# A change to a kernel

A Trainium2 kernel in Tile. Each change is traced through the code before it is run; then its result is given, and at the end why.

## The inputs

From the reference program:

~~~python
D_MODEL = 1024
BATCH = 1
SEQ = 256
DEPTH = 2
PL_DIM = 256
EPS = 1e-6
A_WIDTH = 512
A_GROUPS = 8
CONV_W = 3
SB_HEADS = 8
SB_HEAD_DIM = 64
SB_WIDTH = SB_HEADS * SB_HEAD_DIM
Q_BLOCK = 128
IN_EVEN = 3 * A_WIDTH + 3 * SB_WIDTH
MIX_EVEN = A_WIDTH + SB_WIDTH
C_WIDTH = 2048
C_GROUPS = 8
C_GROUP_DIM = C_WIDTH // C_GROUPS
CHUNK = 128
N_GROUPS = 4
EXP_PER_GROUP = 8
N_EXPERTS = N_GROUPS * EXP_PER_GROUP
TOP_K = 2
D_EXPERT = 256
N_EVEN = (DEPTH + 1) // 2
N_ODD = DEPTH // 2
kernel_name = "hybrid_conv_stickbreak_gmlp_hmoe"
_drawn_inputs = setup_inputs
def setup_inputs(seed: int = 0) -> dict:
    key = jax.random.key(seed)
    ks = jax.random.split(key, 24)
    D = D_MODEL
    return {
        "x": _nrm(ks[0], (BATCH, SEQ, D), 1.0),
        "p": _nrm(ks[1], (DEPTH, BATCH, SEQ, PL_DIM), 1.0),
        "norm_mix": _gain(ks[2], (DEPTH, D)),
        "norm_ffn": _gain(ks[3], (DEPTH, D)),
        "norm_pl": _gain(ks[4], (DEPTH, D)),
        "final_norm": _gain(ks[5], (D,)),
        "w_in_even": _nrm(ks[6], (N_EVEN, D, IN_EVEN), D ** -0.5),
        "conv_w_even": _nrm(ks[7], (N_EVEN, CONV_W, A_WIDTH), CONV_W ** -0.5),
        "w_out_even": _nrm(ks[8], (N_EVEN, MIX_EVEN, D), MIX_EVEN ** -0.5),
        "w_in_odd": _nrm(ks[9], (N_ODD, D, 2 * C_WIDTH), D ** -0.5),
        "g_v_odd": _gain(ks[10], (N_ODD, C_WIDTH)),
        "w_s_odd": _nrm(ks[11], (N_ODD, C_GROUPS, CHUNK, CHUNK), CHUNK ** -0.5),
        "b_s_odd": 1.0 + _nrm(ks[12], (N_ODD, C_GROUPS, CHUNK), 0.02),
        "w_out_odd": _nrm(ks[13], (N_ODD, C_WIDTH, D), C_WIDTH ** -0.5),
        "router_c": _nrm(ks[14], (DEPTH, D, N_GROUPS), D ** -0.5),
        "router_c_b": _nrm(ks[15], (DEPTH, N_GROUPS), 0.01),
        "router_f": _nrm(ks[16], (DEPTH, D, N_EXPERTS), D ** -0.5),
        "router_f_b": _nrm(ks[17], (DEPTH, N_EXPERTS), 0.01),
        "moe_w1": _nrm(ks[18], (DEPTH, N_EXPERTS, D, D_EXPERT), D ** -0.5),
        "moe_w3": _nrm(ks[19], (DEPTH, N_EXPERTS, D, D_EXPERT), D ** -0.5),
        "moe_w2": _nrm(ks[20], (DEPTH, N_EXPERTS, D_EXPERT, D), D_EXPERT ** -0.5),
        "w_pe": _nrm(ks[21], (DEPTH, PL_DIM, D), PL_DIM ** -0.5),
        "w_pg": _nrm(ks[22], (DEPTH, D, D), D ** -0.5),
    }
def setup_inputs(seed=0):
    import zlib
    import numpy as np
    out = dict(_drawn_inputs(seed))
    spreads = {}
    factors = {'norm_pl': 34.405,
     'final_norm': 7.271,
     'g_v_odd': 25.588,
     'b_s_odd': 17.959,
     'router_c_b': 24.66,
     'router_f_b': 3.669}
    for name, (base, spread) in spreads.items():
        noise = np.random.default_rng([zlib.crc32(name.encode()), seed]).standard_normal(out[name].shape)
        drawn = base * np.exp(spread * noise) if base else spread * noise
        out[name] = __import__('jax').numpy.asarray(drawn.astype(out[name].dtype))
    for name, factor in factors.items():
        out[name] = (out[name] * factor).astype(out[name].dtype)
    return out
~~~

## The kernel

This version passes the check below. Parts that the changes do not touch are left out, as marked.

~~~python
from contextlib import ExitStack
import concourse.bass as bass
import concourse.tile as tile
from concourse import mybir
from concourse.bass import ds
F32 = mybir.dt.float32
F32R = mybir.dt.float32r
BF16 = mybir.dt.bfloat16
I32 = mybir.dt.int32
AF = mybir.ActivationFunctionType
ALU = mybir.AluOpType
AX = mybir.AxisListType
P = 128
T = 256
D = 1024
KD = 8
EPS = 1e-6
NG = 4
EPG = 8
NQ = 8
CAP = 32
NE = 32
DE = 256
HEADS = 8
NEG = -1.0e30
BUFS = 25
SPARE = 1
HOLD = (9, 2, 9, 8, 8, 6, 8, 2)
MOE_HOLD = (1, 5, 10, 6, 1, 1, 0)
UP_PIECES = 2
DOWN_PIECES = 2
MIX_PIECES = 1
AHEAD = 2
OVER_AT = 5
REST_AT = 3
WARM = 28
GAP_WARM = 40
PE_AT = 4
ALIGN = 64
FFN_C, PL_C, MIX_C, NCOL = 28, 44, 60, 68
EVEN_ENG = "aadaad"
def body(tc, x, p, norm_mix, norm_ffn, norm_pl, final_norm,
# ... lines 43 to 49 left out
    cp = ctx.enter_context(tc.tile_pool(name="cp", bufs=1))
    rawp = ctx.enter_context(tc.tile_pool(name="rawp", bufs=BUFS))
    ap_ = ctx.enter_context(tc.tile_pool(name="actp", bufs=2))
    sp_ = ctx.enter_context(tc.tile_pool(name="smallp", bufs=2))
    pp = ctx.enter_context(tc.tile_pool(name="pp", bufs=2, space=bass.MemoryType.PSUM))
    def f(a):
        return a.bitcast(F32)
    def psum(name, tag="mm", dt=F32):
        n = 1024 if tag == "y" else 512
        return pp.tile([P, n], dt, name=name, tag=tag)
    def big(name, shape, dt=F32):
        return rawp.tile(shape, dt, name=name, tag="raw")
# ... lines 62 to 64 left out
    def carve(name, *widths):
        t, o, views = big(name, [P, 2048]), 0, []
        for w in widths:
            views.append(t[:, o:o + w])
            o += w
        return views
    def act(name, shape, dt=F32):
        tag = act_tag.get(name, name)
        return ap_.tile(shape, dt, name=name, tag=tag, bufs=2 if tag in twice else 1)
    pairs = ("gts", "ss", "rstd", "msq")
    def small(name, shape, dt=F32):
        return sp_.tile(shape, dt, name=name, tag=name, bufs=2 if name in pairs else 1)
    loads, units = [], []
    pos = {"load": 0, "split": 0, "take": 0, "hold": HOLD[0]}
    raws = {}
    done = {}
    def add_unit(srcs, eng="a", pieces=None, col=None):
        loads.append(srcs)
        width = sum(src.shape[1] * src.shape[2] for src, _ in srcs)
        units.append((width, eng, pieces or max(MIX_PIECES, len(srcs)), col))
    def emit_loads():
        while (pos["load"] < len(loads)
               and len(raws) + 2 * len(done) + 1 + SPARE + pos["hold"] <= BUFS):
            i = pos["load"]
            raw = rawp.tile([P, 2048], F32, name="raw", tag="raw")
            for src, o in loads[i]:
                a, b = src.shape[1], src.shape[2]
                nc.sync.dma_start(raw[:, o:o + a * b].rearrange("p (a b) -> p a b", b=b), src)
            raws[i] = raw
            pos["load"] += 1
    def split_pieces(i, apart=False):
        width, eng, pieces, col = units[i]
        wh = rawp.tile([P, 2048], F32R, name="wh", tag="raw")
        wl = rawp.tile([P, 2048], F32R, name="wl", tag="raw")
        raw = raws.pop(i)
        done[i] = (wh, wl)
        def hi(j):
            c = slice(j * width // pieces, (j + 1) * width // pieces)
            if col is not None:
                nc.scalar.activation(wh[:, c], raw[:, c], AF.Copy, scale=cols[:, col + j:col + j + 1])
            elif eng == "a":
                nc.scalar.copy(wh[:, c], raw[:, c])
            else:
                nc.vector.tensor_copy(wh[:, c], raw[:, c])
        def lo(j):
            c = slice(j * width // pieces, (j + 1) * width // pieces)
            if col is not None:
                nc.vector.scalar_tensor_tensor(wl[:, c], raw[:, c], cols[:, col + j:col + j + 1],
                                               f(wh[:, c]), op0=ALU.mult, op1=ALU.subtract)
            else:
                nc.vector.tensor_tensor(wl[:, c], raw[:, c], f(wh[:, c]), op=ALU.subtract)
        def piece(j):
            hi(j)
            lo(j)
        if apart:
            return [(lambda j=j: hi(j), lambda j=j: lo(j)) for j in range(pieces)]
        return [lambda j=j: piece(j) for j in range(pieces)]
    def ahead(n=None, between=None):
# ... lines 123 to 133 left out
        if between is not None:
            between()
    def take(b, defer=False, keep=False):
        i = pos["take"]
        ahead(1 if defer else AHEAD + 1)
        pos["take"] += 1
        if not keep:
            for j in [j for j in done if j < i]:
                done.pop(j)
            emit_loads()
        return [w[:, 0:units[i][0]].rearrange("p (a b) -> p a b", b=b) for w in done[i]]
    def take_raw(n, b):
        first = pos["take"]
        pos["take"] += n
        pos["split"] = max(pos["split"], pos["take"])
        for j in [j for j in done if j < first]:
            done.pop(j)
        return first, [raws[first + i].rearrange("p (a b) -> p a b", b=b) for i in range(n)]
    def drop_raw(first, n):
        for i in range(first, first + n):
            raws.pop(i)
        emit_loads()
    def col_chunk(w, c0, parts=1, **kw):
        v = w[:, c0:c0 + 256].rearrange("(k p) n -> p k n", p=P)
        n = KD // parts
        add_unit([(v[:, i * n:(i + 1) * n, :], i * n * 256) for i in range(parts)],
                 **kw)
    def row_chunks(w, c0, col=None):
        v = w[:, c0:c0 + 512].rearrange("(k p) n -> p k n", p=P)
        for k0 in (0, 4):
            add_unit([(v[:, k0:k0 + 4, :], 0)], pieces=None if col is None else 4,
                     col=None if col is None else col + k0)
    def out_chunk(w, kt, **kw):
        add_unit([(w.rearrange("(k p) n -> p k n", p=P)[:, kt:kt + 2, :], 0)], **kw)
    def pe_unit(li):
        add_unit([(w_pe[li].rearrange("(p j) n -> p j n", j=2), 0)], pieces=2)
    def moe_units(li):
        def four(w, q, k):
            for e in range(4 * q, 4 * q + 4):
                add_unit([(w[li, e].rearrange("(p k) n -> p k n", k=k), 0)], None)
        for q in range(NQ):
            four(moe_w1, q, KD)
            if q > 0:
                four(moe_w2, q - 1, 2)
            if q == PE_AT:
                pe_unit(li)
            four(moe_w3, q, KD)
        four(moe_w2, NQ - 1, 2)
# ... lines 182 to 189 left out
    EVEN_ORDER = [4, 0, 6, 2]
    for i, kt in enumerate(EVEN_ORDER):
        out_chunk(wo, kt)
    def layer_units(li):
        moe_units(li)
        for c0 in (0, 512):
            row_chunks(w_pg[li], c0, PL_C + 8 * li)
# ... lines 197 to 206 left out
    def mm3(ps, xs, ws, start, stop, between=None):
        n = len(xs)
        seq = ([(x[0], w[0]) for x, w in zip(xs, ws)] + [(x[1], w[0]) for x, w in zip(xs, ws)]
               + [(x[0], w[1]) for x, w in zip(xs, ws)])
        for i, (x, w) in enumerate(seq):
            nc.tensor.matmul(ps, x, w, start=start and i == 0, stop=stop and i == 3 * n - 1)
            if i == 2 * n - 1 and between is not None:
                between()
    h = cp.tile([P, 2, D], F32, name="h")
# ... lines 216 to 221 left out
    ones_b = cp.tile([P, P], BF16, name="ones_b")
    nc.vector.memset(ones_b, 1.0)
    mhalf = cp.tile([P, 2], F32, name="mhalf")
# ... lines 225 to 231 left out
    ident = cp.tile([P, P], F32, name="ident")
    nc.vector.tensor_scalar(ident, jp, 0.0, None, op0=ALU.is_equal)
    ident_b = cp.tile([P, P], BF16, name="ident_b")
    nc.vector.tensor_copy(ident_b, ident)
    negmask = cp.tile([P, P], BF16, name="negmask")
    nc.vector.tensor_scalar(negmask, jp, 0.0, NEG, op0=ALU.is_le, op1=ALU.mult)
    upper_b = cp.tile([P, P], BF16, name="upper_b")
    nc.vector.tensor_scalar(upper_b, jp, 0.0, None, op0=ALU.is_gt)
    slots = cp.tile([P, CAP], F32, name="slots")
    nc.gpsimd.iota(slots, pattern=[[1, CAP]], base=-1000, channel_multiplier=0,
                   allow_small_or_imprecise_dtypes=True)
    own = cp.tile([P, 2, EPG], F32, name="own")
# ... lines 244 to 248 left out
    thr = cp.tile([P, 8, 8], F32, name="thr")
# ... lines 250 to 255 left out
    gffn = cp.tile([P, 2, KD], F32, name="gffn")
    nc.gpsimd.dma_start(gffn, norm_ffn.rearrange("l (p k) -> p l k", k=KD))
    cp.tile([P, ALIGN // 4], F32, name="pad")
    nc.gpsimd.dma_start(rows[0:12, :], conv_w_even[0].rearrange("i (j c) -> (i j) c", c=P))
    nc.gpsimd.dma_start(rows[12:28, :], g_v_odd[0].rearrange("(j c) -> j c", c=P))
    gcols = cp.tile([P, 8], F32, name="gcols")
    cols = cp.tile([P, NCOL], F32, name="cols")
    conv_c, gv_c = 0, 12
    def make_cols(dst, src, n, warm=0):
        tpc = psum("tpc", "tp")
        for _ in range(warm):
            nc.tensor.matmul(tpc[:, 128:256], ones_b, ones_b, start=True, stop=True)
        nc.tensor.transpose(tpc[:, 0:n], src, ident[0:n, 0:n])
        nc.vector.tensor_copy(dst, tpc[:, 0:n])
    def router_operands(li):
        wr = cp.tile([P, KD, 36], F32, name=f"wr{li}", tag="wr")
        nc.gpsimd.dma_start(wr[:, :, 0:NG], router_c[li].rearrange("(k p) n -> p k n", p=P))
        nc.gpsimd.dma_start(wr[:, :, NG:36], router_f[li].rearrange("(k p) n -> p k n", p=P))
        br = cp.tile([P, 36], F32, name=f"br{li}", tag="br", bufs=2)
        nc.gpsimd.dma_start(br[:, 0:NG], router_c_b[li:li + 1, :].to_broadcast([P, NG]))
        nc.gpsimd.dma_start(br[:, NG:36], router_f_b[li:li + 1, :].to_broadcast([P, NE]))
        return wr, br
    class Norm:
        def __init__(self):
            self.ss = small("ss", [P, 2, 2])
            self.r = None
        def square(self, tt, n):
            c = slice(n * 512, (n + 1) * 512)
            junk = act("junk", [P, 512], BF16)
            nc.scalar.activation(junk, h[:, tt, c], AF.Square, scale=1.0 / 32.0,
                                 accum_out=self.ss[:, tt, n:n + 1])
        def rstd(self, tts=(0, 1)):
            if self.r is None:
                self.r = small("rstd", [P, 2])
            s = slice(tts[0], tts[-1] + 1)
            rstd_of(self.r[:, s], self.ss[:, s, 0], self.ss[:, s, 1])
            return self.r
        def rows(self):
            ps = psum("rb", "tp")
            for tt in range(2):
                nc.tensor.transpose(ps[:, tt * P:(tt + 1) * P],
                                    self.r[:, tt:tt + 1].to_broadcast([P, P]), ident)
            rb = act("rbc", [P, T])
            nc.vector.tensor_copy(rb, ps[:, 0:T])
            return rb
    def rstd_of(r, a, b):
        e = small("msq", [P, 2])[:, 0:a.shape[1]]
        nc.vector.scalar_tensor_tensor(e, a, EPS, b, op0=ALU.add, op1=ALU.add)
        nc.gpsimd.tensor_tensor(r, e, mhalf[:, 0:a.shape[1]], op=ALU.pow)
    def turned(tt, n):
        tp = psum("tp", "tp")
        for j in range(4):
            k = 4 * n + j
            nc.tensor.transpose(tp[:, j * P:(j + 1) * P], h[:, tt, k * P:(k + 1) * P], ident)
        return tp.rearrange("p (k t) -> p k t", t=P)
    def turn(tt, n, hi, lo, col=None):
        tv = turned(tt, n)
        dh = hi[:, 4 * n:4 * n + 4, tt * P:(tt + 1) * P]
        if col is not None:
            xt = big("xt", [P, 4, P])
            g = cols[:, col + 4 * n:col + 4 * n + 4].unsqueeze(2).to_broadcast([P, 4, P])
            nc.vector.tensor_tensor(xt, tv, g, op=ALU.mult)
            tv = xt
        nc.scalar.copy(dh, tv)
        dl = lo[:, 4 * n:4 * n + 4, tt * P:(tt + 1) * P]
        def low():
            nc.vector.tensor_tensor(dl, tv, f(dh), op=ALU.subtract)
        return low
    def proj_cols(xH, xL, first=False):
        wh, wl = take(256)
        ps = psum("pc")
# ... lines 327 to 340 left out
        return ps.rearrange("p (c t) -> p c t", t=T)
    def proj_rows(xH, xL, tag="mm", hook=None, mid=None):
        pss = [psum("pr", tag)[:, 0:512] for _ in range(2)]
        for i in range(2):
            ahead()
            wh, wl = take(512, True)
            for tt in range(2):
                rows_part(pss[tt], xH, xL, wh, wl, i, tt, slice(0, 512),
                          hook if i == 0 and tt == 1 else None)
                if i == 0 and tt == 0 and mid is not None:
                    mid()
        return pss
    def rows_part(ps, xH, xL, wh, wl, i, tt, c, between=None):
        s = slice(tt * P, (tt + 1) * P)
        mm3(ps, [(xH[:, 4 * i + k, s], xL[:, 4 * i + k, s]) for k in range(4)],
            [(wh[:, k, c], wl[:, k, c]) for k in range(4)], i == 0, i == 1, between)
    def out_acc(ps, ys, first, last, after=None, more=0):
        ahead(1 if last else AHEAD + 1 + more)
        wh, wl = take(D, True)
        for n in range(2):
            c = slice(n * 512, (n + 1) * 512)
            for tt in range(2):
                s = slice(tt * P, (tt + 1) * P)
                mm3(ps[tt][:, c], [(yH[:, s], yL[:, s]) for yH, yL in ys],
                    [(wh[:, j, c], wl[:, j, c]) for j in range(2)], first, last)
                if after is not None:
                    after(tt, n)
    def add_h(ps, tt, n):
        c = slice(n * 512, (n + 1) * 512)
        nc.vector.tensor_tensor(h[:, tt, c], h[:, tt, c], ps, op=ALU.add)
    def turn_plain(tt, n, hT):
        tv = turned(tt, n)
        nc.scalar.copy(hT[:, 4 * n:4 * n + 4, tt * P:(tt + 1) * P], tv)
    hk = h.rearrange("t a (p k) -> t a k p", k=KD)
    def finish_mixer(li, ops, ys, nxt, wr):
        pos["hold"] = MOE_HOLD[0]
        g = cols[:, FFN_C + 8 * li:FFN_C + 8 * li + 8].unsqueeze(2).to_broadcast([P, KD, 36])
# ... lines 378 to 380 left out
        def logits(tt, n):
            for k in range(4 * n, 4 * n + 4):
                nc.tensor.matmul(lps[:, tt * 64:tt * 64 + 36], hT[:, k, tt * P:(tt + 1) * P],
                                 wr[:, k, :], start=(tt == 0 and k == 0), stop=True,
                                 skip_group_check=True)
        def after(tt, n):
            add_h(ops[tt][:, n * 512:(n + 1) * 512], tt, n)
            if n == 0 or tt == 0:
                nxt.square(tt, n)
            if (tt, n) == (0, 1):
                turn_plain(0, 0, hT)
                turn_plain(1, 0, hT)
# ... lines 393 to 402 left out
        for tt in range(2):
# ... lines 404 to 411 left out
    def bt(a):
        return a.unsqueeze(1).to_broadcast([P, 2, T])
    def even_mixer(norm, late_loads):
        xH = big("xTH", [P, KD, T], F32R)
        xL = big("xTL", [P, KD, T], F32R)
# ... lines 417 to 420 left out
        for tt in range(2):
# ... lines 422 to 424 left out
        first = split_pieces(0, apart=True)
        pos["split"] = 1
        def view(a):
            return a.rearrange("p (a t) -> p a t", t=P)
# ... lines 429 to 449 left out
        ps = proj_cols(xH, xL, first=True)
# ... lines 451 to 454 left out
        ps = proj_cols(xH, xL)
# ... lines 456 to 466 left out
        for tt in range(2):
# ... lines 468 to 471 left out
        sx = [rawp.tile([P, 2048], F32R, name="spx", tag="raw") for _ in range(2)]
# ... lines 473 to 475 left out
        def att_z(hp):
            z = pp.tile([P, 2, 512], F32, name="z", tag="y")
# ... lines 478 to 507 left out
        def att_sum(hp):
            z = zs[hp]
            for i in range(2):
                for x in xs[hp]:
                    nc.tensor.matmul(z[:, i, 0:384], negtri, x[:, i], start=False, stop=True,
                                     skip_group_check=True)
                for x in xs[hp]:
                    nc.tensor.matmul(z[:, i, 128:256], negones, x[:, i, 256:384], start=False,
                                     stop=True, skip_group_check=True)
            nc.scalar.activation(sps[hp], z[:, :, 0:384], AF.Exp)
        def att_av(hp):
            aT = sps[hp]
            yb = psum("yb", "tp")[:, 0:T]
            for tt, c in ((0, slice(0, T)), (1, slice(P, T))):
                for i in range(2):
                    vs = slice(hp * P + i * 64, hp * P + (i + 1) * 64)
                    nc.tensor.matmul(yb[i * 64:(i + 1) * 64, c], v[:, tt, vs],
                                     aT[:, i, c.start + 128 * tt:c.stop + 128 * tt],
                                     start=(tt == 0), stop=True, skip_group_check=tt == 1)
            nc.scalar.copy(yH[:, 4 + hp, :], yb)
            nc.vector.tensor_tensor(yL[:, 4 + hp, :], yb, f(yH[:, 4 + hp, :]), op=ALU.subtract)
        def conv(gps, i):
            nc.vector.tensor_tensor(zc, gps, hs, op=ALU.mult)
            acc = hs
# ... lines 532 to 541 left out
            return acc
        def conv_out(bps, acc, i):
            nc.vector.tensor_tensor(acc, bps, acc, op=ALU.mult)
            nc.scalar.copy(yH[:, 2 * i:2 * i + 2, :], acc)
            nc.vector.tensor_tensor(yL[:, 2 * i:2 * i + 2, :], acc, f(yH[:, 2 * i:2 * i + 2, :]),
                                    op=ALU.subtract)
# ... lines 548 to 566 left out
        nxt = Norm()
# ... lines 568 to 573 left out
        return nxt, lps, xc
    def odd_mixer(norm, xH, xL, w_sT, b_bc, make_w_sT, wr, hook):
        rb = None
        pos["hold"] = HOLD[6]
# ... lines 578 to 596 left out
        def proj_u(n):
            ups = proj_cols(xH, xL)
            u, gt = ug[:, n % 2, 0], ug[:, n % 2, 1]
            nc.vector.tensor_tensor(u, ups, bt(rb), op=ALU.mult)
            nc.scalar.activation(u, u, AF.Gelu_apprx_tanh)
            return u, gt
# ... lines 603 to 635 left out
        nxt = Norm()
# ... lines 637 to 652 left out
    def turn_p(ptok):
        pHL = big("pHL", [P, 2, 2, T], F32R)
        pH, pL = pHL[:, 0], pHL[:, 1]
        for tt in range(2):
            tp = psum("tp", "tp")
            for k in range(2):
                nc.tensor.transpose(tp[:, k * P:(k + 1) * P], ptok[:, tt, k::2], ident)
            tv = tp[:, 0:256].rearrange("p (k t) -> p k t", t=P)
            dh = pH[:, :, tt * P:(tt + 1) * P]
            nc.scalar.copy(dh, tv)
            nc.vector.tensor_tensor(pL[:, :, tt * P:(tt + 1) * P], tv, f(dh), op=ALU.subtract)
        return pH, pL
    def embed(pT, wpe, pe, n, tt):
        pH, pL = pT
        wh, wl = wpe
        s = slice(tt * P, (tt + 1) * P)
        ps = psum("peps", "tp")
        mm3(ps, [(pH[:, j, s], pL[:, j, s]) for j in range(2)],
            [(wh[:, j, n * 512:(n + 1) * 512], wl[:, j, n * 512:(n + 1) * 512])
             for j in range(2)], True, True)
        nc.scalar.copy(pe[:, tt, n * 512:(n + 1) * 512], ps)
    def moe(li, norm, lps, xc, br):
        r = norm.r
        lg = small("lg", [P, 2, 36])
        def bc(a, n):
            return a.unsqueeze(2).to_broadcast([P, 2, n])
        def rank_in(vals, n, tagp):
            d = act(tagp + "d", [P, 2, n, n])
            nc.vector.tensor_tensor(d, vals.unsqueeze(2).to_broadcast([P, 2, n, n]),
                                    vals.unsqueeze(3).to_broadcast([P, 2, n, n]), op=ALU.subtract)
            nc.vector.tensor_tensor(d, d, thr[:, 0:n, 0:n].unsqueeze(1).to_broadcast([P, 2, n, n]),
                                    op=ALU.is_gt)
            rk = small(tagp + "r", [P, 2, n])
            nc.vector.tensor_reduce(rk, d, axis=AX.X, op=ALU.add)
            return rk
        def by_expert(a, b):
            return (a.unsqueeze(2).to_broadcast([P, 2, NG, EPG]),
                    b.unsqueeze(3).to_broadcast([P, 2, NG, EPG]))
        rps = psum("rps", "mm")
        for tt in range(2):
# ... lines 693 to 695 left out
        G = small("G", [P, 2, NG])
# ... lines 697 to 704 left out
        for tt in range(2):
            nc.vector.scalar_tensor_tensor(Mb[:, tt], rk[:, tt].unsqueeze(1).to_broadcast([P, NG, EPG]),
                                           1.5, G[:, tt].unsqueeze(2).to_broadcast([P, NG, EPG]),
                                           op0=ALU.is_lt, op1=ALU.mult)
        Mf = Mb.rearrange("p a g e -> p a (g e)")
        for tt in range(2):
            o = rps[:, NE * tt:NE * tt + NE]
            for a in range(tt + 1):
                nc.tensor.matmul(o, ones_b if a < tt else upper_b, Mf[:, a, :],
                                 start=(tt == 0), stop=True, skip_group_check=True)
        for a in range(2):
            nc.tensor.matmul(rps[:, 64:64 + NE], ones_b, Mf[:, a, :], start=False,
                             stop=True, skip_group_check=True)
        rank = rps[:, 0:64].rearrange("p (a e) -> p a e", a=2)
        place = small("place", [P, 2, NE])
        nc.vector.scalar_tensor_tensor(place, Mf, -1000.0, rank, op0=ALU.mult, op1=ALU.add)
        S, xg = {}, {}
        def select(g):
            S[g] = act("S", [P, 2, EPG, CAP])
            for tt in range(2):
                nc.vector.tensor_tensor(
                    S[g][:, tt], place[:, tt, g * EPG:(g + 1) * EPG].unsqueeze(2).to_broadcast(
                        [P, EPG, CAP]),
                    slots.unsqueeze(1).to_broadcast([P, EPG, CAP]), op=ALU.is_equal)
            S[g] = S[g].rearrange("p a e s -> p a (e s)")
        def gather(g, k0, n, tag, c0=0, c1=256):
            if k0 == 0 and c0 == 0:
                xg[g] = big("xg", [P, KD, 256])
            m = c1 - c0
            src = xc if g == 0 and c0 == 0 else hk
            ps = psum("gat", tag)[:, 0:n * m].rearrange("p (k t) -> p k t", t=m)
            for tt in range(2):
                for k in range(n):
                    nc.tensor.matmul(ps[:, k], src[:, tt, k0 + k, :], S[g][:, tt, c0:c1],
                                     start=(tt == 0 and k * m % 512 == 0), stop=True,
                                     skip_group_check=True)
            nc.vector.tensor_tensor(xg[g][:, k0:k0 + n, c0:c1], ps,
                                    gffn[:, li, k0:k0 + n].unsqueeze(2).to_broadcast([P, n, m]),
                                    op=ALU.mult)
        select(0)
# ... lines 745 to 747 left out
        emit_loads()
        mc, m1 = small("mc", [P, 2]), small("m1", [P, 2])
        nc.vector.tensor_reduce(mc, lc, axis=AX.X, op=ALU.max)
        nc.vector.tensor_reduce(m1, lsel, axis=AX.X, op=ALU.max)
        ec = small("ec", [P, 2, NG])
        nc.vector.tensor_tensor(ec, lc, bc(mc, NG), op=ALU.subtract)
        nc.scalar.activation(ec, ec, AF.Exp)
        nc.vector.tensor_tensor(lsel, lsel, bc(m1, EPG), op=ALU.subtract)
        nc.scalar.activation(lsel, lsel, AF.Exp)
        nc.scalar.activation(small("warm", [P, 1]), mhalf[:, 0:1], AF.Silu)
        nc.vector.scalar_tensor_tensor(lsel, rk, 1.5, lsel, op0=ALU.is_lt, op1=ALU.mult)
        zf = small("zf", [P, 2])
        nc.vector.tensor_reduce(zf, lsel, axis=AX.X, op=ALU.add)
        zc = small("zcs", [P, 2])
        nc.vector.tensor_reduce(zc, ec, axis=AX.X, op=ALU.add)
        nc.vector.tensor_tensor(zf, zf, zc, op=ALU.mult)
        rz = small("rz", [P, 2])
        nc.vector.reciprocal(rz, zf)
        nc.vector.tensor_tensor(rz, rz, r, op=ALU.mult)
        nc.vector.tensor_tensor(lsel, lsel, bc(rz, EPG), op=ALU.mult)
        comb = cp.tile([P, 2, NG, EPG + 1], F32, name="comb", tag="comb")
        nc.vector.tensor_tensor(comb[:, :, :, 0:EPG], *by_expert(lsel, G), op=ALU.mult)
        nc.vector.tensor_copy(comb[:, :, :, EPG], bc(r, NG))
        over = cp.tile([P, 2, NE], F32, name="over", tag="over")
        for tt in range(2):
            nc.vector.scalar_tensor_tensor(
                over[:, tt].rearrange("p (g e) -> p g e", e=EPG),
                rank[:, tt].rearrange("p (g e) -> p g e", e=EPG), float(CAP),
                comb[:, tt, :, 0:EPG], op0=ALU.is_ge, op1=ALU.mult)
        cmi = small("cmi", [P, NE + 1], I32)
        nc.vector.tensor_copy(cmi[:, 0:NE], rps[:, 64:64 + NE])
        cmax = small("cmax", [P, 1])
        nc.vector.tensor_reduce(cmax, rps[:, 64:64 + NE], axis=AX.X, op=ALU.max)
        nc.vector.tensor_copy(cmi[:, NE:NE + 1], cmax)
        def up(w, q, ws, by):
            ps = psum("hps", "mm")[:, 0:DE]
            first, ts = ws
            x = xg[q // 2]
            for e0 in range(0, 4, by):
                for k in range(KD):
                    for e in range(e0, e0 + by):
                        c = (q % 2) * P + e * CAP
                        nc.tensor.matmul(ps[e * CAP:(e + 1) * CAP, :], x[:, k, c:c + CAP],
                                         ts[e][:, k, :], start=(k == 0), stop=(k == KD - 1))
                drop_raw(first + e0, by)
            return ps
        def places(q):
            c = slice((q % 2) * P, (q % 2 + 1) * P)
            s = S[q // 2]
            ps = psum("sl", "tp")
            for tt in range(2):
                nc.tensor.matmul(ps[:, 0:EPG + 1], s[:, tt, c], comb[:, tt, q // 2, :],
                                 start=(tt == 0), stop=(tt == 1))
            for tt in range(2):
                nc.tensor.transpose(ps[:, 128 + tt * P:128 + (tt + 1) * P], s[:, tt, c], ident)
            gt = small("gts", [P, 2])
            nc.vector.tensor_copy(gt[:, 1:2], ps[:, EPG:EPG + 1])
            nc.vector.scalar_tensor_tensor(small("gjunk", [P, EPG]), ps[:, 0:EPG], 1.0,
                                           own[:, q % 2, :], op0=ALU.mult, op1=ALU.mult,
                                           accum_out=gt[:, 0:1])
            st = act("ST", [P, T], F32R)
            nc.scalar.copy(st, ps[:, 128:128 + T])
            return gt, st
        def silu(ps, gt):
            sl = act("sl", [P, DE])
            nc.scalar.activation(sl, ps, AF.Silu, scale=gt[:, 1:2])
            return sl
        def hidden(sl, ps):
            he = act("he", [P, DE])
            nc.vector.tensor_tensor(he, sl, ps, op=ALU.mult)
            return he
        def turn_hidden(he, gs=None):
            tp = psum("htp", "tp")
            for j in range(2):
                nc.tensor.transpose(tp[:, j * P:(j + 1) * P], he[:, j::2], ident)
            if gs is None:
                gs = act("gHL", [P, 2, P])
            nc.scalar.copy(gs, tp[:, 0:256].rearrange("p (j t) -> p j t", t=P))
            return gs
        def down(gs, after=None):
            pss = []
            first, ts = take_raw(4, D)
            for n in range(2):
                c = slice(n * 512, (n + 1) * 512)
                ps = psum("yps", "mm")
                pss.append(ps)
                for j in range(2):
                    for e in range(4):
                        s = slice(e * CAP, (e + 1) * CAP)
                        nc.tensor.matmul(ps[s, :], gs[:, j, s], ts[e][:, j, c], start=(j == 0),
                                         stop=(j == 1))
                if after is not None:
                    after(ps, n)
            drop_raw(first, 4)
            return pss
        def weigh(ps, gt, n, o):
            c = slice(n * 512, (n + 1) * 512)
            nc.scalar.activation(o[:, 0, c], ps, AF.Copy, scale=gt[:, 0:1])
            nc.vector.scalar_tensor_tensor(o[:, 1, c], ps, gt[:, 0:1], f(o[:, 0, c]), op0=ALU.mult,
                                           op1=ALU.subtract)
        def scatter(q, st, o, tt, n):
            s = slice(tt * P, (tt + 1) * P)
            c = slice(n * 512, (n + 1) * 512)
            ps = acc[tt][:, c]
            nc.tensor.matmul(ps, st[:, s], o[:, 0, c], start=(q == 0), stop=False,
                             skip_group_check=True)
            nc.tensor.matmul(ps, st[:, s], o[:, 1, c], start=False, stop=True,
                             skip_group_check=True)
        def overflow():
            cnt = nc.values_load(cmi[0:1, NE:NE + 1], min_val=0, max_val=T)
            with tc.If(cnt > CAP):
                xT = big("xov", [P, KD, T])
                tmp = big("tov", [P, 8, DE])
                for k in range(KD):
                    ps = psum("xop", "tp")[:, 0:T]
                    for tt in range(2):
                        nc.tensor.transpose(ps[:, tt * P:(tt + 1) * P], hk[:, tt, k, :], ident)
                    nc.scalar.activation(xT[:, k, :], ps, AF.Copy,
                                         scale=gffn[:, li, k:k + 1])
                with tc.For_i(0, NE, 1) as ei:
                    def whole(w, k):
                        t = rawp.tile([P, 2048], F32, name="wo", tag="raw")
                        t = t.rearrange("p (a b) -> p a b", a=k)
                        nc.sync.dma_start(t, w[li, ds(ei, 1)].rearrange(
                            "o (p k) n -> p (o k) n", k=k))
                        return t
                    w1, w3, w2 = whole(moe_w1, KD), whole(moe_w3, KD), whole(moe_w2, 2)
                    for tt in range(2):
                        hp = psum("hps", "mm")
                        for i, wt in enumerate((w1, w3)):
                            for k in range(KD):
                                nc.tensor.matmul(hp[:, i * DE:(i + 1) * DE],
                                                 xT[:, k, tt * P:(tt + 1) * P], wt[:, k, :],
                                                 start=(k == 0), stop=(k == KD - 1))
                        sl, he = tmp[:, 4 * tt], tmp[:, 4 * tt + 1]
                        nc.scalar.activation(sl, hp[:, 0:DE], AF.Silu, scale=r[:, tt:tt + 1])
                        nc.vector.scalar_tensor_tensor(he, sl, over[:, tt, ds(ei, 1)],
                                                       hp[:, DE:2 * DE], op0=ALU.mult,
                                                       op1=ALU.mult)
                        gT = turn_hidden(he, tmp[:, 4 * tt + 2].rearrange("p (j t) -> p j t", j=2))
                        for n in range(2):
                            c = slice(n * 512, (n + 1) * 512)
                            yp = psum("yop", "tp")
                            for j in range(2):
                                nc.tensor.matmul(yp, gT[:, j, :], w2[:, j, c], start=(j == 0),
                                                 stop=(j == 1))
                            add_h(yp, tt, n)
        extra = []
        acc = []
        def pop():
            if extra:
                extra.pop(0)()
        def down_out(q, gs, pl):
            pss = down(gs)
            if q == 0:
                acc.extend(psum("acc", "y") for _ in range(2))
            o = big("o", [P, 2, D], F32R)
            for n in range(2):
                weigh(pss[n], pl[0], n, o)
                for tt in range(2):
                    extra.append(lambda tt=tt, n=n: scatter(q, pl[1], o, tt, n))
        pos["hold"] = MOE_HOLD[4]
        pl, gs = {}, None
        for q in range(NQ):
            p1 = up(1, q, take_raw(4, DE), 4)
            if q == PE_AT - 1:
                pos["hold"] = MOE_HOLD[1]
                ptok = load_p(li)
            pl[q] = places(q)
            sl = silu(p1, pl[q][0])
            if q > 0:
                gs = turn_hidden(he)
                down_out(q - 1, gs, pl.pop(q - 1))
            if q == PE_AT:
                pe = big("pe", [P, 2, D])
                pT = turn_p(ptok)
                wpe = take(D, True)
                for n in range(2):
                    for tt in range(2):
                        extra.append(lambda n=n, tt=tt: embed(pT, wpe, pe, n, tt))
            p3 = up(3, q, take_raw(4, DE), 4)
            he = hidden(sl, p3)
            if q == 0:
                gather(0, 0, 4, "y", P, 2 * P)
                gather(0, 4, 4, "y", P, 2 * P)
            while extra:
                pop()
            if q % 2 == 1 and q // 2 < NG - 1:
                select(q // 2 + 1)
                for k0 in range(0, KD, 2):
                    gather(q // 2 + 1, k0, 2, "tp")
            if q == OVER_AT:
                pos["hold"] = MOE_HOLD[2]
            if q == OVER_AT + 1:
                overflow()
                pos["hold"] = MOE_HOLD[3]
                emit_loads()
        pos["hold"] = HOLD[2]
        gs = turn_hidden(he)
        oF = big("oF", [P, D])
        gt, st = pl.pop(NQ - 1)
        st = f(st)
        nxt = Norm()
        first = []
        def after(ps, n):
            c = slice(n * 512, (n + 1) * 512)
            nc.scalar.activation(oF[:, c], ps, AF.Copy, scale=gt[:, 0:1])
            if n == 0:
                first.extend(split_pieces(pos["split"], apart=True))
                pos["split"] += 1
            for j in (2 * n, 2 * n + 1):
                first[j][0]()
                if n == 0:
                    first[j][1]()
        def sums(tt, n):
            ps = acc[tt][:, n * 512:(n + 1) * 512]
            nc.tensor.matmul(ps, st[:, tt * P:(tt + 1) * P], oF[:, n * 512:(n + 1) * 512],
                             start=False, stop=True, skip_group_check=True)
            return ps
        down(gs, after)
        xH = big("xTH", [P, KD, T], F32R)
        xL = big("xTL", [P, KD, T], F32R)
        pss = [sums(0, 0), sums(1, 0)]
        add_h(pss[0], 0, 0)
        nxt.square(0, 0)
        add_h(pss[1], 1, 0)
        low0 = turn(0, 0, xH, xL)
        pss.append(sums(0, 1))
        low1 = turn(1, 0, xH, xL)
        nxt.square(1, 0)
        low0()
        first[2][1]()
        first[3][1]()
        low1()
        def rest():
            pss.append(sums(1, 1))
            for tt in range(2):
                add_h(pss[2 + tt], tt, 1)
                nxt.square(tt, 1)
            nxt.rstd()
            acc.clear()
            pss.clear()
        return pe, nxt, xH, xL, rest
    def per_layer(norm, pe, xH, xL, rest, turn_next=None):
        nxt = Norm()
        if turn_next is None:
            hg = big("hg", [P, 2, D])
            g = big("grow", [P, D])
            nc.gpsimd.dma_start(g, final_norm.unsqueeze(0).to_broadcast([P, D]))
        def hook0():
            for t in range(2):
                turn(t, 1, xH, xL)()
        def hook1():
            if turn_next is not None:
                for t in range(2):
                    turn_next(t, 0)
        def sigmoid(ps, tt, gt):
            nc.scalar.activation(gt, ps, AF.Sigmoid, scale=r[:, tt:tt + 1])
            return gt
        def gated(gt, tt, c):
            nc.vector.tensor_tensor(gt, gt, pe[:, tt, c], op=ALU.mult)
            nc.vector.tensor_tensor(h[:, tt, c], h[:, tt, c], gt, op=ALU.add)
        def quarters(pss, n, piece=None):
            gts = carve("gts", 512, 512)
            sigmoid(pss[0], 0, gts[0])
            if piece is not None:
                piece[0]()
            sigmoid(pss[1], 1, gts[1])
            for tt in range(2):
                c = slice(n * 512, (n + 1) * 512)
                gated(gts[tt], tt, c)
                if turn_next is None:
                    nc.vector.tensor_tensor(hg[:, tt, c], h[:, tt, c], g[:, c], op=ALU.mult)
                nxt.square(tt, n)
            if piece is not None:
                piece[1]()
        pss = proj_rows(xH, xL, "mm", hook=hook0, mid=rest)
        r = norm.r
        nc.scalar.activation(small("warm", [P, 1]), mhalf[:, 0:1], AF.Sigmoid)
        if turn_next is not None:
            quarters(pss, 0)
            pss = proj_rows(xH, xL, "y", hook=hook1)
            (piece,) = split_pieces(pos["split"], apart=True)
            pos["split"] += 1
            quarters(pss, 1, piece)
            return nxt
        ahead()
        quarters(pss, 0)
        ws = [take(512, True), take(512, True, keep=True)]
        sq = small("ss3", [P, 3])
        rr = small("rfin", [P, 2])
        cs = [(0, 0, 512), (1, 0, 256), (1, 256, 512)]
        pss = []
        for j, (tt, c0, c1) in enumerate(cs):
            pss.append(psum("pr", ("y", "y", "mm")[j])[:, 0:c1 - c0])
            for i in range(2):
                rows_part(pss[j], xH, xL, *ws[i], i, tt, slice(c0, c1))
        gts = carve("gts", 512, 256, 256)
        sigmoid(pss[0], 0, gts[0])
        sigmoid(pss[1], 1, gts[1])
        def scale(tt, c, act):
            c = slice(*c)
            if act:
                nc.scalar.activation(hg[:, tt, c], hg[:, tt, c], AF.Copy,
                                     scale=rr[:, tt:tt + 1])
            else:
                nc.vector.tensor_scalar(hg[:, tt, c], hg[:, tt, c], rr[:, tt:tt + 1], None,
                                        op0=ALU.mult)
        def send(tt):
            nc.sync.dma_start(out[0, tt * P:(tt + 1) * P, :], hg[:, tt])
        for j, (tt, c0, c1) in enumerate(cs):
            o = slice(512 + c0, 512 + c1)
            gated(gts[j], tt, o)
            if j == 2:
                scale(0, (0, D), True)
                send(0)
            junk = act("junk", [P, 512], BF16)
            nc.scalar.activation(junk[:, 0:c1 - c0], h[:, tt, o], AF.Square, scale=1.0 / 32.0,
                                 accum_out=sq[:, j:j + 1])
            nc.vector.tensor_tensor(hg[:, tt, o], h[:, tt, o], g[:, o], op=ALU.mult)
            if j == 1:
                sigmoid(pss[2], 1, gts[2])
                rstd_of(rr[:, 0:1], nxt.ss[:, 0, 0:1], sq[:, 0:1])
                nc.vector.tensor_tensor(sq[:, 1:2], sq[:, 1:2], nxt.ss[:, 1, 0:1], op=ALU.add)
        rstd_of(rr[:, 1:2], sq[:, 1:2], sq[:, 2:3])
        scale(1, (0, 384), True)
        scale(1, (384, D), False)
        send(1)
        return None
    def load_p(li):
        t = big("ptok", [P, 2, 256])
        nc.gpsimd.dma_start(t, p[li, 0].rearrange("(a t) d -> t a d", t=P))
        return t
    late = {}
    def late_loads():
        late["r"] = router_operands(0)
# ... lines 1084 to 1086 left out
    def turn_next(tt, n):
        if not xT:
            xT["h"] = big("xTH1", [P, KD, T], F32R)
            xT["l"] = big("xTL1", [P, KD, T], F32R)
        turn(tt, n, xT["h"], xT["l"], MIX_C)()
# ... lines 1092 to 1099 left out
    def make_w_sT():
        causal = act("causal", [P, P])
        nc.vector.tensor_tensor(causal, upper_b, ident, op=ALU.add)
        for g0 in (0, 4):
            tp = psum("wtp", "tp")
            for k in range(4):
                nc.tensor.transpose(tp[:, k * P:(k + 1) * P], w_raw[:, g0 + k, :], ident)
            nc.vector.tensor_tensor(w_sT[:, g0:g0 + 4, :], tp.rearrange("p (k t) -> p k t", t=P),
                                    causal.unsqueeze(1).to_broadcast([P, 4, P]), op=ALU.mult)
    def hook():
        for t in range(2):
            turn_next(t, 1)
# ... lines 1112 to 1115 left out
_INS = ['x', 'p', 'norm_mix', 'norm_ffn', 'norm_pl', 'final_norm', 'w_in_even', 'conv_w_even',
        'w_out_even', 'w_in_odd', 'g_v_odd', 'w_s_odd', 'b_s_odd', 'w_out_odd', 'router_c',
        'router_c_b', 'router_f', 'router_f_b', 'moe_w1', 'moe_w3', 'moe_w2', 'w_pe', 'w_pg']
def kernel(**inputs):
# ... lines 1120 to 1125 left out
    for name in _INS:
        a = np.ascontiguousarray(inputs[name])
        arrays[f"in_{name}_dram"] = a
        args.append(nc.dram_tensor(f"in_{name}_dram", a.shape, mybir.dt.from_np(a.dtype),
                                   kind="ExternalInput").ap())
    args.append(nc.dram_tensor("out_0_dram", (1, T, D), F32, kind="ExternalOutput").ap())
# ... lines 1132 to 1136 left out
~~~

## The check

Each version is built for the chip and then run in the instruction-level simulator with its race detector on. The run must end, and the outputs must be finite and agree with the reference within bounds. A version can fail by a data race, a semaphore race, a deadlock, NaN or inf, wrong values, a read of memory that it has not written, or a refusal by the build. The simulator fills memory that was never written with NaN and refuses most reads of bytes that still belong to an earlier tile. Tile gives a tile its slot at its first write; tiles of one tag take their slots in the order in which the code first writes them, while other ready work may be reordered; a deadlock over slots is found when the kernel is built. The race detector takes semaphore waits and drains, with what follows from them, as order. Queue order serves between TensorE's matmuls and transposes, except in the row-tile case below; on another engine it does not order a compute instruction's write after an earlier compute instruction's read, whatever the distance. It also counts as data races, when nothing orders them, two engines on one PSUM bank and 32-partition quadrant, reads included; two matmuls from different row tiles of one tiling mode into one bank and quadrant; and two Pool instructions in which different Q7 cores both read or both write the same 16 partitions, the cores being counted from each operand's start partition. A wait on an engine's compute instruction covers its earlier compute instructions. Most reads of SBUF or PSUM bytes last written under another tensor's name are refused, padding included.

## Change 1, to the kernel above

~~~diff
--- before.py
+++ after.py
@@ -798,13 +798,16 @@
             for tt in range(2):
                 nc.tensor.matmul(ps[:, 0:EPG + 1], s[:, tt, c], comb[:, tt, q // 2, :],
                                  start=(tt == 0), stop=(tt == 1))
-            for tt in range(2):
-                nc.tensor.transpose(ps[:, 128 + tt * P:128 + (tt + 1) * P], s[:, tt, c], ident)
+            if q < NQ - 1:
+                for tt in range(2):
+                    nc.tensor.transpose(ps[:, 128 + tt * P:128 + (tt + 1) * P], s[:, tt, c], ident)
             gt = small("gts", [P, 2])
             nc.vector.tensor_copy(gt[:, 1:2], ps[:, EPG:EPG + 1])
             nc.vector.scalar_tensor_tensor(small("gjunk", [P, EPG]), ps[:, 0:EPG], 1.0,
                                            own[:, q % 2, :], op0=ALU.mult, op1=ALU.mult,
                                            accum_out=gt[:, 0:1])
+            if q == NQ - 1:
+                return gt, None
             st = act("ST", [P, T], F32R)
             nc.scalar.copy(st, ps[:, 128:128 + T])
             return gt, st
@@ -824,7 +827,7 @@
                 gs = act("gHL", [P, 2, P])
             nc.scalar.copy(gs, tp[:, 0:256].rearrange("p (j t) -> p j t", t=P))
             return gs
-        def down(gs, after=None):
+        def down(gs):
             pss = []
             first, ts = take_raw(4, D)
             for n in range(2):
@@ -836,8 +839,6 @@
                         s = slice(e * CAP, (e + 1) * CAP)
                         nc.tensor.matmul(ps[s, :], gs[:, j, s], ts[e][:, j, c], start=(j == 0),
                                          stop=(j == 1))
-                if after is not None:
-                    after(ps, n)
             drop_raw(first, 4)
             return pss
         def weigh(ps, gt, n, o):
@@ -944,45 +945,85 @@
                 emit_loads()
         pos["hold"] = HOLD[2]
         gs = turn_hidden(he)
-        oF = big("oF", [P, D])
-        gt, st = pl.pop(NQ - 1)
-        st = f(st)
+        oS = big("oS", [P, 2, 4, T])
+        oF, sts = oS[:, 0], oS[:, 1]
+        gr = small("gr", [P, 4])
+        gps = psum("sl", "tp")
+        for tt in range(2):
+            nc.vector.tensor_copy(
+                oF[:, 2 * tt:2 * tt + 2, :].rearrange("p a (b i s) -> p (a b) i s", b=2, s=CAP),
+                S[NG - 1][:, tt, P:2 * P].rearrange("p (e s) -> p e s", s=CAP).unsqueeze(
+                    2).to_broadcast([P, 4, 4, CAP]))
+        for e in range(4):
+            reps = [oF[:, 2 * tt + e // 2, (e % 2) * P:(e % 2 + 1) * P] for tt in range(2)]
+            for tt in range(2):
+                nc.tensor.matmul(gps[:, 4 * e:4 * e + 4], reps[tt], comb[:, tt, NG - 1, 4:8],
+                                 start=(e == 0 and tt == 0), stop=True, skip_group_check=True)
+            if e % 2 == 0:
+                tps = psum("stp", "mm")
+            for tt in range(2):
+                o = (e % 2) * T + tt * P
+                nc.tensor.transpose(tps[:, o:o + P], reps[tt], ident)
+            if e % 2 == 1:
+                nc.scalar.copy(sts[:, e - 1:e + 1, :], tps.rearrange("p (e t) -> p e t", t=T))
+        nc.vector.tensor_copy(gr, gps[:, 0:16:5])
         nxt = Norm()
-        first = []
-        def after(ps, n):
-            c = slice(n * 512, (n + 1) * 512)
-            nc.scalar.activation(oF[:, c], ps, AF.Copy, scale=gt[:, 0:1])
-            if n == 0:
-                first.extend(split_pieces(pos["split"], apart=True))
-                pos["split"] += 1
-            for j in (2 * n, 2 * n + 1):
-                first[j][0]()
-                if n == 0:
-                    first[j][1]()
-        def sums(tt, n):
-            ps = acc[tt][:, n * 512:(n + 1) * 512]
-            nc.tensor.matmul(ps, st[:, tt * P:(tt + 1) * P], oF[:, n * 512:(n + 1) * 512],
-                             start=False, stop=True, skip_group_check=True)
-            return ps
-        down(gs, after)
+        fourth, ts = take_raw(4, D)
+        def out_of(e):
+            ps = psum("yps", "mm")[:, 0:256]
+            for j in range(2):
+                for i in range(4):
+                    nc.tensor.matmul(ps[i * CAP:(i + 1) * CAP, :], gs[:, j, e * CAP:(e + 1) * CAP],
+                                     ts[e][:, j, i * 256:(i + 1) * 256], start=(j == 0),
+                                     stop=(j == 1))
+            nc.scalar.activation(oF[:, e], ps, AF.Copy, scale=gr[:, e:e + 1])
+        def onto(e, tt, i):
+            r = slice(i * CAP, (i + 1) * CAP)
+            nc.tensor.matmul(acc[tt][:, i * 256:(i + 1) * 256], sts[r, e, tt * P:(tt + 1) * P],
+                             oF[r, e, :], start=False, stop=True, skip_group_check=True,
+                             tile_position=(i * CAP, 0))
+        every = [(0, 0), (1, 1), (0, 2), (1, 3), (1, 0), (0, 1), (1, 2), (0, 3)]
+        out_of(0)
+        out_of(1)
+        for tt, i in every:
+            onto(0, tt, i)
+        out_of(2)
+        for tt, i in every:
+            onto(1, tt, i)
+        out_of(3)
+        for e in (2, 3):
+            for tt, i in ((0, 0), (1, 1), (0, 1), (1, 0)):
+                onto(e, tt, i)
+        drop_raw(fourth, 4)
+        first = split_pieces(pos["split"], apart=True)
+        pos["split"] += 1
         xH = big("xTH", [P, KD, T], F32R)
         xL = big("xTL", [P, KD, T], F32R)
-        pss = [sums(0, 0), sums(1, 0)]
-        add_h(pss[0], 0, 0)
-        nxt.square(0, 0)
-        add_h(pss[1], 1, 0)
+        def second(tt):
+            for e in (2, 3):
+                for i in (2, 3):
+                    onto(e, tt, i)
+            return acc[tt][:, 512:1024]
+        for tt in range(2):
+            add_h(acc[tt][:, 0:512], tt, 0)
+        first[0][0]()
+        first[1][0]()
         low0 = turn(0, 0, xH, xL)
-        pss.append(sums(0, 1))
+        first[2][0]()
+        first[3][0]()
+        pss = [second(0)]
+        low0()
         low1 = turn(1, 0, xH, xL)
-        nxt.square(1, 0)
-        low0()
-        first[2][1]()
-        first[3][1]()
-        low1()
+        for j in range(4):
+            first[j][1]()
+            if j == 1:
+                low1()
+        for tt in range(2):
+            nxt.square(tt, 0)
         def rest():
-            pss.append(sums(1, 1))
+            pss.append(second(1))
             for tt in range(2):
-                add_h(pss[2 + tt], tt, 1)
+                add_h(pss[tt], tt, 1)
                 nxt.square(tt, 1)
             nxt.rstd()
             acc.clear()
~~~

### Trace

1. Hunks in order.
- `places`: for `q == NQ - 1` (7) the two transposes into `ps[:, 128:384]` (tag "tp") and the `ST` copy are skipped. It returns `gt, None`.
- `down`: the `after` parameter goes.
- `down` loop: the `after(ps, n)` call goes.
- Tail of `moe`: new `oS` [P,2,4,256] (tag "raw"), `gr` [P,4], `gps` ("tp"), `tps` and `yps` ("mm"). `out_of` writes four column tiles. `onto` writes `acc[tt]` ("y", 1024 fp32, two banks) from row tile `i*32`. `split_pieces`, `add_h`, `turn`, `second` and `rest` are reordered.

2. `places(7)` and `down`. `pl[7]` is no longer popped, and `down_out` pops only `q - 1` up to 6, so `None` is never used. The one remaining caller is `down(gs)`. Bank `ps` still gets its `start=(tt == 0)` matmul before the Vector reads.

3. The copy into `oF`. The destination `oF[:, 2tt:2tt+2, :]` is 512 elements viewed as [P, (a b)=4, i=4, s=32]. The source is `S[3][:, tt, 128:256]` as [P,4,32], broadcast to [P,4,4,32]. Both have three free dims and are fp32 SBUF on VectorE. Expert e lands in `oF[:, 2tt + e//2, (e%2)*128 : +128]`, which matches `reps[tt]`. `S[3]` is written by `select(3)` at q=5. Both `tt` together write all of `oF` before any read.

4. Gate columns. `gps[:, 4e:4e+4] = reps[tt].T @ comb[:, tt, 3, 4:8]`.
- Row `i*32+s` holds the gates of experts 4..7 for the token in slot s of expert 4+e.
- The wanted column is `4e+e` = 0, 5, 10, 15, which is `gps[:, 0:16:5]`.
- Can the single start lose a sum? `start` at (e=0, tt=0) clears the bank's bits on all four quadrants. For e=1..3, tt=0 finds clear bits on disjoint columns and overwrites, and tt=1 adds. The transposes in between go to `tps`, another tile and bank.
- The sums hold.

5. `sts`. `tps[:, (e%2)*256 + tt*128]` receives `reps[tt]` transposed, with rows (i,s) and columns tokens. The copy after e=1 fills `sts[:, 0:2]`, and the copy after e=3 fills `sts[:, 2:4]`, 512 columns each. The "mm" slots hold `p3` (released by `hidden`), then `tps` twice, then `yps` four times. Each reader depends only on earlier tiles, so no cycle forms.

6. `out_of(e)`. The stationary `gs[:, j, e*32:+32]` is [128,32] and the moving operand is `ts[e][:, j, i*256:+256]`. The output goes to quadrant i, columns 0:256. `start=(j == 0)` clears only its own quadrant. The activation overwrites `oF[:, e]`, whose earlier readers are TensorE instructions on the same tile `oS`, so Tile orders the write after them. `gr` is written from `gps` beforehand.

7. Values of `onto`. `sts[r, e, tt*128:+128]` [32,128] and `oF[r, e, :]` [32,256] both start at partition `i*32`, matching `tile_position=(i*CAP, 0)`. The result is token rows × output columns `i*256:+256`. The bits of `acc` were set by `scatter` from q=0, so `start=False` adds.
- e=0,1 cover all eight (tt,i) through `every`.
- e=2,3 cover i=0,1 in the short list and i=2,3 in `second(0)` and `second(1)`.
- All 32 products appear once.

8. Banks of `onto`. Column `i*256` fp32 is byte `i*1024`. So i=0,1 fall in bank A of `acc[tt]` and i=2,3 in bank B. Every output covers 128 partitions, all four quadrants. `every` for e=0:
- (0,0): acc0 A, row tile 0
- (1,1): acc1 A, row tile 32
- (0,2): acc0 B, row tile 64
- (1,3): acc1 B, row tile 96
- (1,0): acc1 A, row tile 0
- (0,1): acc0 A, row tile 32
- (1,2): acc1 B, row tile 64
- (0,3): acc0 B, row tile 96

The first four use four banks. The fifth enters acc1 A from row tile 0 after the second entered it from row tile 32.

9. Does anything order (1,1) before (1,0)? The Trainium skill, "PSUM — Partial Sum Buffer", states that different row tiles may not access one bank at once and that software must synchronise them. It measured the collision error for two such writes into one bank and quadrant. Both are K=32 matmuls of the same tiling mode.
- Between two TensorE instructions Tile gives queue order only, and the check does not accept queue order across row tiles.
- Between the second and fifth matmul stand only (0,2) and (1,3), both TensorE.
- All eight wait on the same inputs: `oF[:, 0]` from ScalarE and `sts[:, 0]`. Those ScalarE instructions follow `out_of(0)` and precede the first `onto`, so their waits carry no knowledge of (1,1) having finished.
- The columns differ (256:512 against 0:256), so there is no byte dependency either.
- The spacing by three instructions is distance, not a wait or a drain.

The pair is unordered, and so are (0,0)/(0,1), (0,2)/(0,3) and (1,3)/(1,2).

10. The later groups are closer still. The list `((0,0),(1,1),(0,1),(1,0))` puts (1,1) and (1,0) two apart in acc1 A. `second(tt)` issues i=2, 3, 2, 3 back to back into bank B of `acc[tt]`, alternating row tiles 64 and 96 with no other engine's instruction between. Even a chance wait at a group's head cannot separate these. The Trainium skill, "TensorE: Matmul & The Clock Gate", states that matmuls on distinct row groups run concurrently, starting about 4 ns apart.

11. Could the builder refuse first? `tile_position` agrees with the operands' start partitions 0/32/64/96 and output start 0, and both operands are fp32 SBUF. Whether the builder itself rejects two row tiles in one bank, the Trainium skill does not say. The printed lines show no illegal operand.

12. Readers of `acc`. `add_h(acc[tt][:, 0:512])` reads bank A on VectorE after its writers. `second` writes bank B, a different bank. `pss` now holds two entries and `rest` reads `pss[tt]`, bank B. `turn(tt, 0)` follows `add_h(tt, 0)`, and `low0`/`low1` follow their `dh` copies. Both "tp" slots drain. `ss[:, tt, 0]` and `ss[:, tt, 1]` are written before `rstd`.

13. Raw slots. `oS` replaces `oF` one for one (8 KiB). It is now written while the four `moe_w2` raws are live, and `wh`/`wl` are written after `drop_raw`, later than before. `HOLD[2]` = 9 leaves room for `xg`, `o`, `pe`, `oS`, `xH` and `xL`. The full count needs `ahead`, whose deciding lines are left out. All four `hi` pieces precede the four `lo` pieces, each `j` once.

14. Weighing. Shapes, indices and accumulation bits close in steps 3 to 7, and no slot cycle appears in steps 5 and 13. The fault in steps 9 and 10 holds on every schedule, because it lies within TensorE's own stream. It should be met in layer 0 at the first `every` loop, where (1,0) follows (1,1) into bank A of `acc[1]`, and again in `second`. The forecast is a data race by PSUM bank conflict between row tiles, with a build refusal as the lesser alternative.

Verdict before the run: it fails with a data race (chance of passing: 6 in 100).

### Result

The version failed with a data race.

~~~text
PsumBankConflict: PSUM bank conflict (core 0): PE WRITE(acc_1555) and the earlier PE WRITE(acc_1555) both use PSUM bank 4, partitions 0-31, and nothing orders them: the earlier instruction is PE instruction #1786 and engine PE is only synchronized with PE instructions through #1776. PSUM collision: two Tensor Engine matmuls from different row tiles (stationary operands at SBUF partitions 32 and 0, tiling mode 32x128) write the same PSUM bank quadrant (partitions 0-127 and 0-127) without ordering. The PE array runs different row tiles of one tiling mode concurrently; on trn2 this is NRT error 1004 (PSUM_COLLISION) at 4 or more fp32 columns per matmul and silently wrong sums at 1-2 columns.
Prior Instruction I-2764 :  PE Matmult out=[dt.float32@acc_1555_set+256:[[1024, 128], [1, 256]]] in=[dt.float32@oS_2716_set+65536:[[2048, 32], [1, 256]], dt.float32@oS_2716_set+66688:[[2048, 32], [1, 128]]] start_tensor_calc=False stop_tensor_calc=True tile_size=(32, 128) tile_position=(32, 0) 
Current Instruction I-2767 :  PE Matmult out=[dt.float32@acc_1555_set:[[1024, 128], [1, 256]]] in=[dt.float32@oS_2716_set:[[2048, 32], [1, 256]], dt.float32@oS_2716_set+1152:[[2048, 32], [1, 128]]] start_tensor_calc=False stop_tensor_calc=True tile_size=(32, 128) tile_position=(0, 0) 
~~~

## Trying a fix

Step 9 found this fault. The prior write, row tile 32 at `acc_1555` +256, is `onto(0, 1, 1)`; the current one, row tile 0 at +0, is `onto(0, 1, 0)`. Both use bank 4, with PE synchronized only through #1776. Each bank needs one row tile across `onto`.

~~~diff
--- before.py
+++ after.py
@@ -849,10 +849,15 @@
         def scatter(q, st, o, tt, n):
             s = slice(tt * P, (tt + 1) * P)
-            c = slice(n * 512, (n + 1) * 512)
-            ps = acc[tt][:, c]
-            nc.tensor.matmul(ps, st[:, s], o[:, 0, c], start=(q == 0), stop=False,
-                             skip_group_check=True)
-            nc.tensor.matmul(ps, st[:, s], o[:, 1, c], start=False, stop=True,
-                             skip_group_check=True)
+            for b in range(2):
+                c = slice((2 * n + b) * 256, (2 * n + b + 1) * 256)
+                ps = acc[n][:, b * 512 + tt * 256:b * 512 + (tt + 1) * 256]
+                nc.tensor.matmul(ps, st[:, s], o[:, 0, c], start=(q == 0 and tt == 0),
+                                 stop=False, skip_group_check=True)
+                nc.tensor.matmul(ps, st[:, s], o[:, 1, c], start=False, stop=True,
+                                 skip_group_check=True)
+        def add_acc(tt, n):
+            a = h[:, tt, n * 512:(n + 1) * 512].rearrange("p (b c) -> p b c", b=2)
+            v = acc[n].rearrange("p (b t c) -> p b t c", b=2, t=2)
+            nc.vector.tensor_tensor(a, a, v[:, :, tt], op=ALU.add)
         def overflow():
             cnt = nc.values_load(cmi[0:1, NE:NE + 1], min_val=0, max_val=T)
@@ -980,5 +985,6 @@
         def onto(e, tt, i):
             r = slice(i * CAP, (i + 1) * CAP)
-            nc.tensor.matmul(acc[tt][:, i * 256:(i + 1) * 256], sts[r, e, tt * P:(tt + 1) * P],
+            o = (i % 2) * 512 + tt * 256
+            nc.tensor.matmul(acc[i // 2][:, o:o + 256], sts[r, e, tt * P:(tt + 1) * P],
                              oF[r, e, :], start=False, stop=True, skip_group_check=True,
                              tile_position=(i * CAP, 0))
@@ -1004,7 +1010,6 @@
                 for i in (2, 3):
                     onto(e, tt, i)
-            return acc[tt][:, 512:1024]
         for tt in range(2):
-            add_h(acc[tt][:, 0:512], tt, 0)
+            add_acc(tt, 0)
         first[0][0]()
         first[1][0]()
@@ -1012,5 +1017,5 @@
         first[2][0]()
         first[3][0]()
-        pss = [second(0)]
+        second(0)
         low0()
         low1 = turn(1, 0, xH, xL)
@@ -1022,11 +1027,10 @@
             nxt.square(tt, 0)
         def rest():
-            pss.append(second(1))
+            second(1)
             for tt in range(2):
-                add_h(pss[tt], tt, 1)
+                add_acc(tt, 1)
                 nxt.square(tt, 1)
             nxt.rstd()
             acc.clear()
-            pss.clear()
         return pe, nxt, xH, xL, rest
     def per_layer(norm, pe, xH, xL, rest, turn_next=None):
~~~

Column block `i` of both token tiles now fills bank `i` of the four, so `onto` enters a bank from one row tile only, in `every`, the short list and `second`. The new risk is `scatter`: with both `tt` in one bank, only `tt == 0` may start, and `tt == 1` must follow in queue order. `add_acc` reads two banks through a stepped view. Tile counts stay the same, so a fault hidden behind the first is the larger doubt. Chance of passing: 83 in 100.

The patched version passed the check.

The run passes, so it confirms that one row tile per bank across `onto` closes the fault, and the start rule in `scatter` works; the patched version was not run on a chip. It cures the fault and keeps the change, but gives up `scatter`'s 512-column matmuls and the overlap of `add_acc(0, 1)` with `second(1)`. "Each bank needs one row tile across `onto`" is too strong: a wait or drain between the row tiles also serves.

## Why change 1 failed

The rule stands in the message and in the Trainium skill, "PSUM — Partial Sum Buffer", which agree: different row tiles of one tiling mode writing one bank and quadrant need synchronization. Before the change `scatter` and `sums` wrote `acc` with 128-row matmuls, which are not split into row tiles, so queue order served.

A chip would likely be harmed (not run): both sources give error 1004 from 4 columns, these write 256, and `second` issues such pairs back to back.

The trace in hindsight. The forecast was right. Steps 8 and 9 decided it and named the reported pair.

Step 9 holds one false phrase: "Those ScalarE instructions follow `out_of(0)`". The copy into `sts[:, 0:2]` is written at e=1 of the earlier loop, before `out_of(0)`, and the activation into `oF[:, 0]` lies inside it. Both still precede the first `onto`, so the finding stands.

The results settle step 11 and the slot doubt of step 13: the build neither refused nor found a deadlock. Step 13's "leaves room" was a guess resting on the left-out `ahead`. Its "now written while the four `moe_w2` raws are live" names nothing new: before the change `after` wrote `oF` inside `down`, ahead of `drop_raw`. Layer 0 in step 14 is likely, but the message does not name it. The message names none of step 10's pairs. The patched version's pass bears out the values of steps 3 to 7, whose matmuls it keeps with `acc` laid out anew.

To carry over. When a change places matmuls in row tiles, list the PSUM bank, quadrants and row tile of each matmul in issue order. Any two from different row tiles of one tiling mode into one bank and quadrant need a wait that covers the earlier one, or a drain, between them, because disjoint columns and a few instructions of distance do not order them. Laying out the accumulator so that each bank belongs to one row tile removes the need.
